# A change to a kernel

A Trainium2 kernel in raw Bass. Each change is traced through the code before it is run; then its result is given, and at the end why.

## The inputs

From the reference program:

~~~python
D_MODEL = 1024
BATCH = 1
SEQ = 1024
DEPTH = 2
DEC_BATCH = 8
DEC_SEQ = 8
PAST_LEN = 1024
PAGE_SIZE = 128
N_EVEN = (DEPTH + 1) // 2
N_ODD = DEPTH // 2
PLE_DIM = 256
D_FF = 4 * D_MODEL
HG_WIDTH = D_MODEL // 2
HG_HEADS = 4
HG_DK = HG_WIDTH // HG_HEADS
HG_DV = HG_DK
HG_CHUNK = 64
DA_WIDTH = D_MODEL - HG_WIDTH
DA_HEADS = 4
DA_DV = DA_WIDTH // DA_HEADS
DA_DH = DA_DV // 2
DA_QK = DA_HEADS * 2 * DA_DH
Q_BLOCK = 128
IN_SPLITS = [HG_WIDTH, 2 * HG_WIDTH, 3 * HG_WIDTH, 4 * HG_WIDTH,
             4 * HG_WIDTH + DA_QK, 4 * HG_WIDTH + 2 * DA_QK]
IN_COLS = 4 * HG_WIDTH + 2 * DA_QK + DA_WIDTH
RW_HEAD = 64
RW_HEADS = D_MODEL // RW_HEAD
RW_DECAY_LORA = 64
RW_A_LORA = 64
RW_V_LORA = 32
RW_GATE_LORA = 160
ALPHA = (2.0 * DEPTH) ** 0.25
BETA = (8.0 * DEPTH) ** -0.25
LN_EPS = 1e-5
RMS_EPS = 1e-6
GN_EPS = 64e-5
F_MIN = 1e-30
NEG_BIG = -1e30
kernel_name = 'hybrid_hgrn2_diffattn_rwkv7_step'
~~~

The reference program's inputs, by name, type and shape:

~~~text
x_prompt: float32 [1, 1024, 1024]
x_sample: float32 [8, 8, 1024]
cache_k: float32 [1, 80, 128, 4, 2, 64]
cache_v: float32 [1, 80, 128, 4, 128]
state_hgrn: float32 [1, 8, 4, 128, 128]
state_wkv: float32 [1, 8, 16, 64, 64]
state_shift: float32 [1, 8, 1024]
page_table: int32 [8, 8]
p_prompt: float32 [2, 1, 1024, 256]
p_sample: float32 [2, 8, 8, 256]
w_in_even: float32 [1, 1024, 3584]
w_out_even: float32 [1, 1024, 1024]
hg_lb_logits: float32 [1, 512]
hg_norm_g: float32 [1, 128]
da_lam_q1: float32 [1, 64]
da_lam_k1: float32 [1, 64]
da_lam_q2: float32 [1, 64]
da_lam_k2: float32 [1, 64]
da_norm_g: float32 [1, 128]
rw_mix: float32 [1, 6, 1024]
rw_w_r: float32 [1, 1024, 1024]
rw_w_k: float32 [1, 1024, 1024]
rw_w_v: float32 [1, 1024, 1024]
rw_w_o: float32 [1, 1024, 1024]
rw_w0: float32 [1, 1024]
rw_w1: float32 [1, 1024, 64]
rw_w2: float32 [1, 64, 1024]
rw_a0: float32 [1, 1024]
rw_a1: float32 [1, 1024, 64]
rw_a2: float32 [1, 64, 1024]
rw_v0: float32 [0, 1024]
rw_v1: float32 [0, 1024, 32]
rw_v2: float32 [0, 32, 1024]
rw_g1: float32 [1, 1024, 160]
rw_g2: float32 [1, 160, 1024]
rw_k_k: float32 [1, 1024]
rw_k_a: float32 [1, 1024]
rw_r_k: float32 [1, 16, 64]
rw_lnx_g: float32 [1, 1024]
rw_lnx_b: float32 [1, 1024]
ln1_g: float32 [2, 1024]
ln1_b: float32 [2, 1024]
ln2_g: float32 [2, 1024]
ln2_b: float32 [2, 1024]
mlp_up: float32 [2, 1024, 4096]
mlp_down: float32 [2, 4096, 1024]
ple_proj: float32 [2, 256, 1024]
ple_gate: float32 [2, 1024, 1024]
~~~

## The kernel

This version passes the check below. Parts that the changes do not touch are left out, as marked.

~~~python
import math
from contextlib import ExitStack
import concourse.bass as bass
from concourse import mybir
F32 = mybir.dt.float32
F32R = mybir.dt.float32r
BF16 = mybir.dt.bfloat16
I32 = mybir.dt.int32
ALU = mybir.AluOpType
ACT = mybir.ActivationFunctionType
AX = mybir.AxisListType
P = 128
D = 1024
KT = D // P
TP = 1024
NSEQ, LSEQ = 8, 8
TS = NSEQ * LSEQ
T = TP + TS
BLKS = TP // P
HEADS = 4
FF = 4 * D
PLE = 256
PAGES = 8
PAGE = 128
ALPHA = 4.0 ** 0.25
LAM_INIT = 0.8 - 0.6
SPANS = [(0, 512), (512, 512), (1024, TS)]
CUTS = [(0, 364), (364, 364), (728, 360)]
SLOTS = 6
BANK = 512
NEG = -1e30
LEVELS = 7
KV_SLOTS = 5
CH = 64
NCH = TP // CH
RWL = 6
STAGES = {
# ... lines 38 to 43 left out
def before(stage, count):
    total = 0
    for name, sizes in STAGES.items():
        if name == stage:
            return total
        total += count(name, *sizes)
def in_slot(stage, slot, units):
    slots = SLOTS if stage == "in" else 2
    return len(range(slot, units, slots)) if slot < slots else 0
def unit(stage, i, u):
    _, _, per = STAGES[stage]
    slots = SLOTS if stage == "in" else 2
    slot = u % slots
    base = before(stage, lambda s, t, j, n: t * in_slot(s, slot, n))
    return slot, i * in_slot(stage, slot, per) + (base + u // slots)
def job(stage, i, j):
    _, per, _ = STAGES[stage]
    q = j % 2
    in_trip = len(range(q, per, 2))
    base = before(stage, lambda s, t, n, u: t * len(range(q, n, 2)))
    return q, i * in_trip + (base + j // 2), i * per + (before(stage, lambda s, t, n, u: t * n) + j)
def halved(stage, i, j):
    _, per, _ = STAGES[stage]
    base = before(stage, lambda s, t, n, u: 0 if s in ("in", "lora") else t * n)
    return i * per + (base + j)
SPLITS = ("out", "norm0", "norm1", "pt0", "r", "k", "v", "rout", "norm2", "norm3", "pt1")
def split_base(name):
    return sum(2 if n.startswith("pt") else KT for n in SPLITS[:SPLITS.index(name)])
def p1_at(lv, h):
    return 3 * lv + h + 2 if lv < 3 else 2 * lv + h + 4
def x_at(lv, h):
    return 3 * lv + h - 1 if lv < 3 else 2 * lv + h + 1
def trunk_program(nc, a, o):
    with ExitStack() as ctx:
        def sb(name, cols, dt=F32, rows=P):
            return ctx.enter_context(nc.sbuf_tensor(name, [rows, cols], dt))
        def sem(name):
            return ctx.enter_context(nc.semaphore(name))
        xa = sb("xa", KT * T)
        with ExitStack() as views:
            x_hi, x_lo, h_hi, h_lo = (views.enter_context(nc.sbuf_tensor(n, [P, KT * T], F32R))
                                      for n in ("x_hi", "x_lo", "h_hi", "h_lo"))
            wparts = views.enter_context(nc.sbuf_tensor("wparts", [P, SLOTS * 1024], F32R))
        big = sb("big", 32 * T)
        ring = sb("ring", SLOTS * 1024)
# ... lines 89 to 102 left out
        lora2 = sb("lora2", 3 * P)
        pages = ctx.enter_context(nc.sbuf_tensor("pages", [1, NSEQ * PAGES], I32))
        ps = ctx.enter_context(nc.psum_tensor("ps", [P, 8 * BANK], F32))
        EPS_LN, EPS_RMS, EPS_GN, TEN_LN2, NLAM, LAMC = (cst[:, n:n + 1] for n in range(6))
        def xs(t, k, lo=0, n=T):
            return t[:, k * T + lo:k * T + lo + n]
        def blocks(t, width=P):
            return t[:, 0:BLKS * width].rearrange("p (n c) -> p n c", c=width)
        def carve(start, sizes, of=None):
            of = big if of is None else of
            got, at = {}, start
            for name, cols in sizes:
                got[name] = of[:, at:at + cols]
                at += cols
            return got
# ... lines 118 to 146 left out
        rows4 = [big[:, (28 + n) * T:(29 + n) * T] for n in range(4)]
        w = carve(8 * T, [("KK", T), ("R", T), ("K", T), ("SA", T), ("V", T), ("BON", T),
                          ("LW", T), ("C", T), ("EPP", T), ("EP", T), ("RN", T),
                          ("QT", T), ("BONC", T), ("ROWS3", 3 * T)])
        w.update(carve(21 * T, [("VTK", T), ("BTK", T), ("KTK", T)]))
        w.update(carve(28 * T, [("G", 17 * 256)]))
        w.update(carve(17 * T, [("SQ", T), ("GT", T)]))
# ... lines 154 to 188 left out
        (sg_ok, sg_tr, sg_rows, shift_stored, xm_ok, xm_used, lora_ok, rw_masks, rkv_land, lora2_land, g2_land, ws_land,
         rw_mm, rw_dve, rw_act, rw_tr, rw_trc, gr_done, gr_used, pool_made, akv_done, tb_ok,
         p1_done, p1_ok, x_done, x_ok, xtr_done, xtr_ok, tu_done, tu_ok, mhq_done, mhq_ok,
         rkv_used, ws_tr, ws_ok, bum_ok, st_mm, st_ok, sst_mm, y_done,
         so_tr, ev_ok, wkv_stored, gn_mm, gn_act, rw_out, y_tr, y_rows, y_stored) = (
            sem(n) for n in (
            "sg_ok sg_tr sg_rows shift_stored xm_ok xm_used lora_ok rw_masks rkv_land lora2_land g2_land ws_land "
            "rw_mm rw_dve rw_act rw_tr rw_trc gr_done gr_used pool_made akv_done tb_ok "
            "p1_done p1_ok x_done x_ok xtr_done xtr_ok tu_done tu_ok mhq_done mhq_ok "
            "rkv_used ws_tr ws_ok bum_ok st_mm st_ok sst_mm y_done "
            "sot_tr ev_ok wkv_stored gn_mm gn_act rw_out y_tr y_rows y_stored").split())
        scratch = nc.dram_tensor("rkv_scratch", [3, KT, P, T], F32, kind="Internal").ap()
        def pset(q, lo=0, n=T, r0=0, r1=P):
            return ps[r0:r1, q * 3 * BANK + lo:q * 3 * BANK + lo + n]
        def pieces(q, r0=0, r1=P):
            two = ps[r0:r1, q * 3 * BANK:(q * 3 + 2) * BANK].rearrange("p (b c) -> p b c", c=BANK)[:, :, 0:364]
            return [(two, 0, 728), (ps[r0:r1, (q * 3 + 2) * BANK:(q * 3 + 2) * BANK + 360], 728, 360)]
        def like(t, lo):
            return t if lo else t.rearrange("p (b c) -> p b c", c=364)
        def bank(b, n=BANK, lo=0, r0=0, r1=P):
            return ps[r0:r1, b * BANK + lo:b * BANK + lo + n]
        def kv_slot(n):
            s = n % KV_SLOTS
            at = s * 1024 if s < 3 else KT * T + (s - 3) * 1024
            return (e["KV"] if s < 3 else big)[:, at:at + 1024]
# ... lines 214 to 230 left out
        def _(sp):
# ... lines 232 to 247 left out
            def load_unit(stage, i, u, src, kt=KT, width=P):
                slot, used = unit(stage, i, u)
                sp.wait_ge(w_used[slot], used + 1)
                dst = ring[:, slot * 1024:slot * 1024 + kt * width].rearrange("p (k c) -> p k c", c=width)
                sp.dma_start(dst, src.rearrange("(k p) c -> p k c", p=P)).then_inc(w_land[slot], 16)
            def load_in(i, jobs):
                for j in jobs:
                    part = (0, 1, 3, 2, 4, 5, 6)[j]
                    load_unit("in", i, j, a["w_in_even"][0][:, bass.ds(i * P + part * 512, P)])
            def load_s0(i):
                if not isinstance(i, int) or i:
                    sp.wait_ge(attn_done, i)
                sp.dma_start(e["S0"].rearrange("p (b v) -> p b v", v=P),
                             a["state_hgrn"][0][:, bass.ds(i, 1)].rearrange("b a k v -> k (a b) v")
                             ).then_inc(s0_land, 16)
            def load_kv(i):
                load_pages(sp, i, 0, kv_land)
# ... lines 265 to 273 left out
            def load_square(stage, src):
                with sp.Fori(0, STAGES[stage][0]) as i:
                    for j in range(4):
                        load_unit(stage, i, j, src[:, bass.ds(i * 512 + j * P, P)])
# ... lines 278 to 283 left out
                                  a["mlp_down"][layer][bass.ds(i * 1024, 1024), j * P:(j + 1) * P])
                sp.wait_ge(ln_acc, 2 * layer + 2)
                sp.dma_start(pl["ROWS"][:, 0:BLKS * PLE].rearrange("p (n c) -> p n c", c=PLE),
                             a["p_prompt"][layer, 0].rearrange("(n p) c -> p n c", p=P)).then_inc(p_land, 16)
                sp.dma_start(pl["ROWS"][0:TS, BLKS * PLE:9 * PLE],
                             a["p_sample"][layer].rearrange("b t c -> (b t) c")).then_inc(p_land, 16)
                with sp.Fori(0, 4) as i:
                    for j in range(2):
                        cols = bass.ds(i * 256 + j * P, P)
                        load_unit(f"ple{layer}", i, 2 * j, a["ple_gate"][layer][:, cols])
                        load_unit(f"ple{layer}", i, 2 * j + 1, a["ple_proj"][layer][:, cols], kt=2)
            load_square("out", a["w_out_even"][0])
            load_mlp(0)
            sp.wait_ge(ple_ct, 2 + KT)
            load_unit("lora", 0, 0, a["rw_w1"][0], width=64)
            load_unit("lora", 0, 1, a["rw_a1"][0], width=64)
            load_unit("lora", 0, 2, a["rw_g1"][0][:, 0:P])
            load_unit("lora", 0, 3, a["rw_g1"][0][:, P:160], width=32)
            for name in "rkv":
                load_square(name, a["rw_w_" + name][0])
            def load_lora(n):
                sp.dma_start(lora2[0:64, 0:P], a["rw_w2"][0][:, bass.ds(n * P, P)]).then_inc(lora2_land, 16)
                sp.dma_start(lora2[64:P, 0:P], a["rw_a2"][0][:, bass.ds(n * P, P)]).then_inc(lora2_land, 16)
            def load_core(n):
                for m, name in ((1, "K"), (0, "R"), (2, "V")):
                    sp.dma_start(w[name], scratch[m, bass.ds(n, 1)].rearrange("a p t -> p (a t)")).then_inc(rkv_land, 16)
            def load_gate(n):
                sp.dma_start(lora2[:, P:2 * P], a["rw_g2"][0][0:P, bass.ds(n * P, P)]).then_inc(g2_land, 16)
                sp.dma_start(lora2[0:32, 2 * P:3 * P], a["rw_g2"][0][P:160, bass.ds(n * P, P)]).then_inc(g2_land, 16)
            def load_states(n):
                sp.dma_start(w["WS"].rearrange("p (b c) -> p b c", c=CH),
                             a["state_wkv"][0][:, bass.ds(n * 2, 2)].rearrange("b a v k -> (a v) b k")
                             ).then_inc(ws_land, 16)
            for n in range(4):
                sp.wait_ge(rkv_st[n], 16 + 16 * 6)
            sp.wait_ge(xm_used, 6)
            sp.wait_ge(rw_masks, 1)
            load_lora(0)
            load_core(0)
            load_states(0)
            with sp.Fori(0, KT - 1) as i:
                sp.wait_ge(rw_mm, i * 4 + 2)
                load_lora(i + 1)
                sp.wait_ge(rkv_used, i + 1)
                sp.wait_ge(pool_made, i * 3 + 2)
                load_core(i + 1)
                sp.wait_ge(ws_tr, i + 1)
                load_gate(i)
                load_states(i + 1)
            sp.wait_ge(rkv_used, KT)
            load_gate(KT - 1)
            sp.wait_ge(rw_out, KT)
            load_square("rout", a["rw_w_o"][0])
            load_mlp(1)
            for b in range(9):
                n = P if b < BLKS else TS
                dst = o["y_prompt"][0][b * P:(b + 1) * P, :] if b < BLKS else \
                    o["y_sample"].rearrange("b t c -> (b t) c")
                sp.wait_ge(y_rows, b + 1)
                sp.dma_start(dst, yout[0:n, b * D:(b + 1) * D]).then_inc(y_stored, 16)
            sp.wait_ge(y_stored, 9 * 16)
            sp.wait_ge(shift_stored, 2 * 16)
            sp.wait_ge(kv_stored, HEADS * 4 * 16)
            sp.wait_ge(hg_stored, HEADS * 2 * 16)
            sp.wait_ge(wkv_stored, KT * 2 * 16)
        @block.gpsimd
        def _(pool):
            def fill(t, value):
                pool.drain()
                pool.memset(t, value)
            def keep(t, pattern, base, cm, fill=0.0):
                pool.drain()
                pool.affine_select(out=t, in_=t, compare_op=ALU.is_ge, fill=fill, base=base,
                                   pattern=pattern, channel_multiplier=cm)
            def eye(t, n=P):
                fill(t, 1.0)
                keep(t, [[-1, n]], 0, 1)
                keep(t, [[1, n]], 0, -1)
            eye(ident[:, :])
            fill(ones[:, :], 1.0)
            fill(headones[:, :], 0.0)
            pool.drain()
            fill(headones[0:64, 0:64], 1.0)
            fill(headones[64:P, 64:P], 1.0)
            eye(ist[0:64, :], 64)
            eye(ist[64:P, :], 64)
            fill(causal[:, :], 0.0)
            keep(causal[:, :], [[-1, P]], 0, 1, NEG)
            fill(newmask[:, :], 0.0)
            for r in (0, 64):
                nm = newmask[r:r + 64, :]
                keep(nm, [[-1, 64]], 0, 1, NEG)
                keep(nm, [[8, 8], [0, 8]], 7, -1, NEG)
            for col, v in ((EPS_LN, 1e-5), (EPS_RMS, 1e-6), (EPS_GN, 64e-5), (TEN_LN2, 10 * math.log(2.0))):
                fill(col, v)
            fill(bmask, 1.0)
            for r in (0, 64):
                keep(bmask[r:r + 64], [[-8, 8]], 0, 1)
                keep(bmask[r:r + 64], [[8, 8]], 7, -1)
# ... lines 383 to 416 left out
            def norm_sums(n):
                for k in range(1, KT, 2):
                    pool.wait_ge(ln_sq, 8 * n + k + 1)
                    pool.tensor_tensor(ln[f"SQ{k}"], ln[f"SQ{k}"], ln[f"SQ{k - 1}"], ALU.add)
                    pool.drain().then_inc(ln_sqsum, 1)
# ... lines 422 to 460 left out
            def spread(dst, src):
                return pool.tensor_tensor(dst.rearrange("p (b c) -> p b c", c=CH),
                                          src.unsqueeze(1).broadcast_to([P, NSEQ, CH]),
                                          bmask.unsqueeze(2).broadcast_to([P, NSEQ, CH]), ALU.mult)
            def exponent(n):
                pool.wait_ge(rw_dve, n * 8 + 3)
                pool.tensor_tensor(w["EPP"], w["C"], w["LW"], ALU.subtract)
                pool.drain().then_inc(pool_made, 1)
            def chunks(n, p=None):
                pool.wait_ge(rw_dve, n * 8 + 8)
                if p is not None:
                    pool.wait_ge(y_done, p + 1)
                    pool.sem_inc(passed, 1)
# ... lines 474 to 478 left out
                spread(w["VM"], w["VTK"][:, 1024:1088])
                if p is not None:
                    pool.wait_ge(rw_out, p + 1)
                    pool.sem_inc(passed, 1)
                pool.tensor_scalar(w["BONC"], w["BON"], cur[:, 5:6], None, ALU.add)
                pool.drain().then_inc(pool_made, 1)
            def states(i):
                pool.wait_ge(tu_done, i * 3 + 3)
                spread(w["BTM"], w["BTK"][:, 1024:1088])
                pool.wait_ge(tu_ok, i * 3 + 3)
                spread(w["UM"], w["G"][:, 4096 + 2 * CH:4096 + 3 * CH])
                pool.drain().then_inc(bum_ok, 1)
                pool.wait_ge(ev_ok, i * 3 + 3)
                so = w["SO"].rearrange("p (b c) -> p b c", c=CH)
                pool.dma_start(o["wkv_sample"][0][:, bass.ds(i * 2, 2)].rearrange("b a v k -> (a v) b k"),
                               so[:, 0:8, :]).then_inc(wkv_stored, 16)
                pool.dma_start(o["wkv_prompt"][0, 0, bass.ds(i * 2, 2)].rearrange("a v k -> (a v) k"),
                               so[:, 8, :]).then_inc(wkv_stored, 16)
# ... lines 497 to 507 left out
        def _(act):
            def f(out, in_, func, **kw):
                return act.activation(out, in_, func, **kw)
# ... lines 511 to 521 left out
            def rsqrt_mean(dst, src, n, eps):
                f(dst, src, ACT.Ln, scale=1.0 / n, bias=eps)
                act.drain()
                return f(dst, dst, ACT.Exp, scale=-0.5)
            def by_block(dst, q):
                f(dst[:, 0:1024], pset(q, 0, 1024), ACT.Copy)
                return f(dst[0:TS, 1024:1152], pset(q, 1024, P, 0, TS), ACT.Copy)
# ... lines 529 to 533 left out
                def job_is_done(j):
                    q, used, n = job("in", i, j)
                    act.wait_ge(job_done, n + 1)
                    return q
# ... lines 538 to 616 left out
            def norm(n, src, dst, g, b):
                for k in range(KT):
                    act.wait_ge(ln_xc, 8 * n + k + 1)
                    f(ln[f"SQ{k}"], xs(src, k), ACT.Square).then_inc(ln_sq, 1)
                act.wait_ge(ln_var, n + 1)
                rsqrt_mean(ln["RSTD"], pset(1), D, EPS_LN).then_inc(ln_rstd, 1)
                for k in range(KT):
                    act.wait_ge(ln_y, 8 * n + k + 1)
                    f(xs(dst, k), xs(src, k), ACT.Identity, scale=par[:, g + k:g + k + 1],
                      bias=par[:, b + k:b + k + 1]).then_inc(ln_done, 1)
                    act.drain()
                    f(xs(x_hi if n % 2 == 0 else h_hi, k), xs(dst, k), ACT.Copy).then_inc(xhi_ok, 1)
            def split_w(stage, i, j, cols=1024):
                slot, used = unit(stage, i, j)
                act.wait_ge(w_land[slot], used * 16 + 16)
                act.wait_ge(job_done, job(stage, i, j)[2] - 1)
                f(w_hi[j % 2][:, 0:cols], ring[:, slot * 1024:slot * 1024 + cols], ACT.Copy).then_inc(whi_ok, 1)
            def square(stage):
                with act.Fori(0, 2) as i:
                    for j in range(4):
                        split_w(stage, i, j)
            def split_rhs(n, src):
                for k in range(KT):
                    f(xs((h_hi, r_hi)[n], k), xs(src, k), ACT.Copy).then_inc(xhi_ok, 1)
# ... lines 641 to 694 left out
            def evacuate(m, name, i, j):
                q, used, n = job(name, i, j)
                act.wait_ge(job_done, n + 1)
                act.wait_ge(rkv_st[j], 16 * i + 16 * (2 * m + 1))
                for src, lo, n in pieces(q):
                    last = f(like(rows4[j][:, lo:lo + n], lo), src, ACT.Copy)
                last.then_inc(job_free[q], 1)
                act.drain()
                act.dma_start(scratch[m, i * 4 + j],
                              rows4[j]).then_inc(rkv_st[j], 16)
# ... lines 705 to 718 left out
            def decay_in(n):
                act.wait_ge(rw_dve, n * 8 + 1)
                act.wait_ge(rw_mm, n * 4 + 1)
                f(w["LW"], bank(5, T), ACT.Sigmoid, bias=cur[:, 0:1]).then_inc(rw_act, 1)
            def rate_in(n):
                act.wait_ge(rw_mm, n * 4 + 2)
                f(w["SA"], bank(5, T), ACT.Sigmoid, bias=cur[:, 1:2]).then_inc(rw_act, 1)
            def key_square(n):
                act.wait_ge(rw_dve, n * 8 + 2)
                f(w["RN"], w["KK"], ACT.Square).then_inc(rw_act, 1)
            def key_log(n):
                act.wait_ge(rw_dve, n * 8 + 5)
                f(w["RN"], w["RN"], ACT.Ln)
            def exponents(n):
                f(w["RN"], w["RN"], ACT.Exp, scale=-0.5, bias=TEN_LN2).then_inc(rw_act, 1)
                act.wait_ge(pool_made, n * 3 + 1)
                f(w["EPP"], w["EPP"], ACT.Exp)
                f(w["EP"], w["C"], ACT.Exp)
                act.drain()
                f(w["C"], w["C"], ACT.Exp, scale=-1.0).then_inc(rw_act, 1)
            def centred():
                f(w["SQ"], bank(5, T), ACT.Square)
                f(w["YS"], bank(5, T), ACT.Copy).then_inc(gn_act, 1)
            def deviation(p):
                act.wait_ge(gn_mm, p * 3 + 2)
                rsqrt_mean(w["SQ"], bank(5, T), 64, EPS_GN).then_inc(gn_act, 1)
            def gate(p):
                act.wait_ge(gn_mm, p * 3 + 3)
                f(w["GT"], bank(5, T), ACT.Copy).then_inc(gn_act, 1)
            def chunks(n, p=None):
                act.wait_ge(gr_done, n * 5 + 3)
# ... lines 750 to 752 left out
                f(w["AA"][:, 2048:2112], bank(4, CH, 448), ACT.Copy).then_inc(rw_trc, 1)
                if p is not None:
                    act.wait_ge(gn_mm, p * 3 + 1)
                    centred()
                act.wait_ge(rw_tr, n * 4 + 1)
                f(w["VTK"][:, 0:1024], bank(0, 1024), ACT.Copy).then_inc(rw_trc, 1)
                act.wait_ge(rw_tr, n * 4 + 2)
                f(aa[:, :, :, 0:CH], bank(2, 1024).rearrange("p (n h c) -> p n h c", h=2, c=CH),
                  ACT.Copy).then_inc(rw_trc, 1)
                if p is not None:
                    deviation(p)
                act.wait_ge(akv_done, n + 1)
                for h in range(2):
                    f(aa[:, :, h, CH:P], bank(2 + h).rearrange("p (n c) -> p n c", c=CH), ACT.Copy)
                f(w["AA"][:, 2112:2176], bank(4, CH), ACT.Copy).then_inc(rw_trc, 1)
                if p is not None:
                    gate(p)
            def grow(i, lv, h):
                if lv < RWL - 1:
                    act.wait_ge(x_done, i * 10 + x_at(lv, h))
                    f(w["X"][:, h * 512:(h + 1) * 512], bank(2 + h), ACT.Copy).then_inc(x_ok, 1)
                act.wait_ge(xtr_done, i * 10 + (2 * lv - 1 + h))
                f(w["XT"][:, h * 512:(h + 1) * 512], bank(h), ACT.Copy).then_inc(xtr_ok, 1)
            def inverse(i, n=None):
                act.wait_ge(ws_tr, i + 1)
                f(w["ST0"], bank(5), ACT.Copy).then_inc(ws_ok, 1)
                for lv in range(1, RWL):
                    if lv < 3:
                        act.wait_ge(x_done, i * 10 + x_at(lv, -1))
                        f(w["X"][:, 1024:1088], bank(4, CH, CH), ACT.Copy)
                        f(w["XT"][:, 1024:1088], bank(4, CH, 2 * CH), ACT.Copy).then_inc(x_ok, 1)
                    grow(i, lv, 0)
                    grow(i, lv, 1)
                    if n is not None:
                        if lv == 1:
                            decay_in(n)
                        if lv == 2:
                            rate_in(n)
                            key_square(n)
                        if lv == 4:
                            key_log(n)
            def states(i, n=None):
# ... lines 795 to 797 left out
                f(g_tu[0], bank(2, 1024).rearrange("p (n m c) -> p n m c", m=2, c=CH), ACT.Copy).then_inc(tu_ok, 1)
                if n is not None:
                    exponents(n)
                for c in range(NCH):
# ... lines 802 to 812 left out
                act.wait_ge(so_tr, i * 2 + 2)
                if n is not None:
                    act.wait_ge(rw_dve, n * 8 + 8)
                f(w["SO"][:, 512:576], bank(6, CH), ACT.Copy).then_inc(ev_ok, 1)
# ... lines 817 to 829 left out
            states(KT - 1)
            act.wait_ge(gn_mm, 3 * KT - 2)
            centred()
            deviation(KT - 1)
# ... lines 834 to 848 left out
        def _(v):
            def tt(out, x, y, op):
                return v.tensor_tensor(out, x, y, op)
# ... lines 852 to 905 left out
                def halves(t, lv):
                    m, n = 1 << lv, (T if lv < 3 else TP)
                    r = t[:, 0:n].rearrange("p (n h m) -> p n h m", h=2, m=m)
                    return r[:, :, 0, :], r[:, :, 1, :], m, n // (2 * m)
# ... lines 910 to 1019 left out
            def split_w(stage, i, j, cols=1024):
                slot, used = unit(stage, i, j)
                v.wait_ge(whi_ok, halved(stage, i, j) + 1)
                tt(w_lo[j % 2][:, 0:cols], ring[:, slot * 1024:slot * 1024 + cols], w_hi[j % 2][:, 0:cols].bitcast(F32),
                   ALU.subtract).then_inc(w_used[slot], 1)
                v.drain().then_inc(wlo_ok, 1)
# ... lines 1026 to 1053 left out
                def low(k):
                    v.wait_ge(xhi_ok, split_base(f"norm{n}") + k + 1)
                    tt(xs(lo, k), xs(xa, k), xs(hi, k).bitcast(F32), ALU.subtract).then_inc(xlo_ok, 1)
# ... lines 1057 to 1062 left out
            def mlp(layer):
# ... lines 1064 to 1066 left out
                def trip(i, final):
                    v.drain().then_inc(hlo_ok, 1)
                    for j in range(1, 2 * KT + 1):
                        if j < 2 * KT:
                            split_w(stage, i, j)
                        elif not final:
                            split_w(stage, i + 1, 0)
                        t = j - 1
# ... lines 1075 to 1147 left out
                def low(k):
                    v.wait_ge(xhi_ok, split_base("rkv"[n]) + k + 1)
                    tt(xs(r_lo, k), xs(mixed[1], k), xs(r_hi, k).bitcast(F32), ALU.subtract).then_inc(xlo_ok, 1)
# ... lines 1151 to 1163 left out
            def cur_in(n, first=False):
                if not first:
                    v.wait_ge(pool_made, n * 3)
                    v.tensor_copy(cur[:, 9:10], cur[:, 4:5])
                    v.drain()
                v.tensor_copy(cur[:, 0:7].unsqueeze(2), par7[:, :, bass.ds(n, 1)])
                v.drain()
                v.tensor_scalar(cur[:, 7:8], cur[:, 3:4], -1.0, 1.0, ALU.mult, ALU.add)
                v.drain().then_inc(rw_dve, 1)
            def decay_sums(n):
                v.wait_ge(rkv_land, n * 48 + 48)
                v.tensor_scalar(w["KK"], w["K"], cur[:, 2:3], None, ALU.mult).then_inc(rw_dve, 1)
                v.wait_ge(rw_act, n * 5 + 1)
                v.tensor_scalar(w["LW"], w["LW"], -math.exp(-0.5), None, ALU.mult)
                v.drain()
                v.tensor_tensor_scan(w["C"], reset[:, :], w["LW"], 0.0, ALU.mult, ALU.add)
                v.drain().then_inc(rw_dve, 1)
            def keys(n):
                v.wait_ge(rw_act, n * 5 + 2)
                v.tensor_scalar(w["EP"], w["SA"], cur[:, 3:4], cur[:, 7:8], ALU.mult, ALU.add)
                v.drain()
                tt(w["K"], w["K"], w["EP"], ALU.mult).then_inc(rw_dve, 1)
                v.wait_ge(rw_mm, n * 4 + 3)
                v.tensor_scalar(w["RN"], bank(5, T), 1e-24, 2.0 ** 20, ALU.max, ALU.mult).then_inc(rw_dve, 1)
            def bonus_in(n):
                v.drain()
                v.wait_ge(pool_made, n * 3 + 1)
                v.scalar_tensor_tensor(out=w["LW"], in0=w["R"], scalar=cur[:, 6:7], in1=w["K"],
                                       op0=ALU.mult, op1=ALU.mult).then_inc(rw_dve, 1)
            def bonus(n):
                v.wait_ge(rw_mm, n * 4 + 4)
                tt(w["BON"], bank(5, T), w["V"], ALU.mult).then_inc(rw_dve, 1)
            def rows_a(n):
                v.drain()
                v.wait_ge(rw_act, n * 5 + 4)
                tt(w["RN"], w["KK"], w["RN"], ALU.mult)
                v.drain()
                v.wait_ge(rw_act, n * 5 + 5)
                v.scalar_tensor_tensor(out=w["KK"], in0=w["RN"], scalar=-1.0, in1=w["EPP"],
                                       op0=ALU.mult, op1=ALU.mult)
            def rows_b():
                v.drain()
                tt(w["SA"], w["RN"], w["SA"], ALU.mult)
                v.drain()
                tt(w["SA"], w["SA"], w["C"], ALU.mult)
            def rows_rk():
                v.drain()
                tt(w["R"], w["R"], w["EP"], ALU.mult)
                v.tensor_copy(small[:, 64:80], w["EP"][:, CH - 1:TP:CH])
                v.tensor_copy(small[:, 80:88], w["EP"][:, TP + 7:T:LSEQ])
                tt(w["K"], w["K"], w["C"], ALU.mult)
                v.drain().then_inc(rw_dve, 1)
            halves_ = lambda t: t.rearrange("p (n c) -> p n c", c=CH)
            g17 = w["G"].rearrange("p (n c) -> p n c", c=256)[:, :, 0:CH]
            def gram_mask(n, done, bk, at, cols):
                v.wait_ge(gr_done, n * 5 + done)
                mk, k = (smask, 2) if cols == 256 else (gmask, 4)
                tt(w["G"][:, at:at + cols].rearrange("p (n c) -> p n c", c=P),
                   bank(bk, cols).rearrange("p (n c) -> p n c", c=P),
                   mk.unsqueeze(1).broadcast_to([P, k, P]), ALU.mult).then_inc(gr_used, 1)
            def level_mask(i, lv, h):
                v.wait_ge(p1_done, i * 15 + p1_at(lv, h))
                lm = lmask[:, lv * CH:(lv + 1) * CH]
                dst = w["P1" if lv else "X"]
                if h < 0:
                    tt(dst[:, 1024:1088], bank(4, CH), lm, ALU.mult).then_inc(p1_ok, 1)
                else:
                    tt(halves_(dst[:, h * 512:(h + 1) * 512]), halves_(bank(h)),
                       lm.unsqueeze(1).broadcast_to([P, BLKS, CH]), ALU.mult).then_inc(p1_ok, 1)
            def chunks(n, p=None):
                for done, blk in ((1, 0), (2, 2), (3, 8), (4, 4), (5, 6)):
                    if blk == 8:
                        gram_mask(n, done, 4, 4096, 256)
                    else:
                        for h in range(2):
                            gram_mask(n, done, 2 * h + blk // 2 % 2, h * 2048 + blk * 256, 512)
                v.tensor_copy(small[:, 40:64], small[:, 64:88])
                v.drain()
                tt(g17, g17, ist[:, :].unsqueeze(1).broadcast_to([P, 17, CH]), ALU.add)
                v.drain().then_inc(p1_ok, 1)
                tt(halves_(w["XT"]), g17, umask.unsqueeze(1).broadcast_to([P, 17, CH]), ALU.mult)
                for h in (-1, 0, 1):
                    level_mask(n, 0, h)
                if p is not None:
                    v.wait_ge(gn_act, p * 3 + 2)
                    tt(w["YS"], w["YS"], w["SQ"], ALU.mult)
                    v.drain()
                    v.scalar_tensor_tensor(out=w["YS"], in0=w["YS"], scalar=cur[:, 9:10], in1=w["BONC"],
                                           op0=ALU.mult, op1=ALU.add)
                    v.drain()
                    v.wait_ge(gn_act, p * 3 + 3)
                    tt(xa[:, bass.ds(p * T, T)], w["YS"], w["GT"], ALU.mult).then_inc(rw_out, 1)
                v.wait_ge(rw_tr, n * 4 + 3)
                v.tensor_copy(w["BTK"][:, 0:1024], bank(5, 1024)).then_inc(tb_ok, 1)
                v.wait_ge(rw_tr, n * 4 + 4)
                v.tensor_copy(w["KTK"][:, 0:1024], bank(5, 1024)).then_inc(tb_ok, 1)
            def inverse(i, n=None):
                for lv in range(1, RWL):
                    for h in ((-1, 0, 1) if lv < 3 else (0, 1)):
                        level_mask(i, lv, h)
                    if n is not None:
                        if lv == 1:
                            cur_in(n)
                        if lv == 2:
                            decay_sums(n)
                        if lv == 3:
                            keys(n)
                        if lv == 4:
                            bonus_in(n)
            def states(i, n=None):
                v.wait_ge(tu_done, i * 3 + 3)
                v.tensor_copy(w["G"][:, 2048:4096].rearrange("p (n m r c) -> p n m r c", m=2, r=2, c=CH)[:, :, :, 0],
                              bank(0, 1024).rearrange("p (n m c) -> p n m c", m=2, c=CH)).then_inc(tu_ok, 1)
                v.wait_ge(mhq_done, i * 4 + 1)
                tt(halves_(w["MT"]), halves_(bank(2, 1024)), ist[:, :].unsqueeze(1).broadcast_to([P, NCH, CH]),
                   ALU.add).then_inc(mhq_ok, 1)
                if n is not None:
                    bonus(n)
                    rows_a(n)
                v.wait_ge(pool_made, i * 3 + 2)
                v.wait_ge(mhq_done, i * 4 + 3)
                tt(w["QT"][:, 0:TP], bank(2, 1024), w["QT"][:, 0:TP], ALU.add).then_inc(mhq_ok, 1)
                v.wait_ge(mhq_done, i * 4 + 4)
                tt(w["QT"][:, TP:T], bank(6, TS), w["QT"][:, TP:T], ALU.add)
                tt(halves_(w["MTS"]), halves_(bank(4)), ist[:, :].unsqueeze(1).broadcast_to([P, NSEQ, CH]),
                   ALU.add).then_inc(mhq_ok, 1)
                if n is not None:
                    rows_b()
                v.wait_ge(sst_mm, i + 1)
                tt(halves_(w["SN"]), halves_(bank(5)), small[:, 56:64].unsqueeze(2).broadcast_to([P, NSEQ, CH]),
                   ALU.mult).then_inc(mhq_ok, 1)
                if n is not None:
                    rows_rk()
            cur_in(0, True)
            decay_sums(0)
            keys(0)
            bonus_in(0)
            bonus(0)
            rows_a(0)
            rows_b()
            rows_rk()
            chunks(0)
            with v.Fori(0, KT - 1) as i:
                inverse(i, i + 1)
                states(i, i + 1)
# ... lines 1309 to 1312 left out
            v.tensor_copy(cur[:, 9:10], cur[:, 4:5])
            v.wait_ge(gn_act, 3 * KT - 1)
            tt(w["YS"], w["YS"], w["SQ"], ALU.mult)
            v.drain()
            v.scalar_tensor_tensor(out=w["YS"], in0=w["YS"], scalar=cur[:, 9:10], in1=w["BONC"],
                                   op0=ALU.mult, op1=ALU.add)
            v.drain()
            v.wait_ge(gn_act, 3 * KT)
            tt(w["YS"], w["YS"], w["GT"], ALU.mult).then_inc(rw_out, 1)
            residual("rout", lo8, xa, r_hi, r_lo)
# ... lines 1323 to 1330 left out
        def _(pe):
            def mm(out, lhsT, rhs, start=True, stop=True):
                return pe.matmul(out, lhsT, rhs, start=start, stop=stop, skip_group_check=True)
            def warm(b, n):
                for _ in range(n):
                    mm(bank(b, P), ones[:, :], ident[:, :])
# ... lines 1337 to 1369 left out
            def project_rows(stage, i, j, u, lhs):
                q, used, _ = job(stage, i, j)
                pe.wait_ge(job_free[q], used + 1)
                slot, before_ = unit(stage, i, u)
                pe.wait_ge(w_land[slot], before_ * 16 + 16)
                for b in range(9):
                    n = P if b < BLKS else TS
                    for k in range(KT):
                        last = mm(pset(q, b * P, P, 0, n), xs(lhs, k, b * P, n),
                                  ring[:, slot * 1024 + k * P:slot * 1024 + (k + 1) * P], k == 0, k == KT - 1)
                last.then_inc(w_used[slot], 1)
                pe.drain().then_inc(job_done, 1)
            def wide(q, lhsT, rhs, start=True, stop=True):
                for lo, n in SPANS:
                    last = mm(pset(q, lo, n), lhsT, rhs[:, lo:lo + n], start, stop)
                return last
            def rows_of(q, src):
                for b in range(9):
                    n = P if b < BLKS else TS
                    last = pe.transpose(pset(q, b * P, P, 0, n), src[:, b * P:b * P + n], ident[:, :])
                return last
# ... lines 1391 to 1447 left out
                def scores(qb):
                    if qb:
                        pe.wait_ge(probs_ok, i * 8 + qb)
                    n = (qb + 1) * P
                    for c, bk in ((0, 3), (1, 6)):
                        rows = slice(64 * c, 64 * c + 64)
                        for lo in range(0, n, BANK):
                            m = min(BANK, n - lo)
                            last = mm(bank(bk, m, lo), e["DQ"][rows, qb * P:(qb + 1) * P], e["DK"][rows, lo:lo + m])
                    last.then_inc(qk_done, 1)
# ... lines 1458 to 1477 left out
                def landed(n):
                    s = n % KV_SLOTS
                    per = len(range(s, 16, KV_SLOTS))
                    for land in (kv_land[s], kv_odd_land[s]):
                        pe.wait_ge(land, i * (64 * per) + 64 * (n // KV_SLOTS + 1))
                    return kv_slot(n)
# ... lines 1484 to 1532 left out
            def square(stage, hi, lo, read=None):
                def split(k):
                    pe.wait_ge(xlo_ok, split_base(stage) + k + 1)
                for t in range(KT):
                    dense(stage, t // 4, t % 4, hi, lo, ready=None if t else split, read=read if t == KT - 1 else None)
            def norm(n):
                pe.wait_ge(ln_acc, n + 1)
                wide(0, ones[:, :], accum).then_inc(ln_mean, 1)
                for p in range(KT // 2):
                    pe.wait_ge(ln_sqsum, 4 * n + p + 1)
                    last = wide(1, ones[:, :], ln[f"SQ{2 * p + 1}"], p == 0, p == KT // 2 - 1)
                last.then_inc(ln_var, 1)
                if n % 2:
                    pe.wait_ge(ln_done, 8 * n + 8)
            def mlp(layer):
                with pe.Fori(0, 4) as i:
                    def normed(k):
                        pe.wait_ge(xlo_ok, split_base(f"norm{2 * layer}") + k + 1)
                    def squared(k):
                        if k in (0, KT - 1):
                            pe.wait_ge(hlo_ok, i * 9 + (36 * layer + (8 if k == 0 else 9)))
# ... lines 1554 to 1595 left out
            def hold(semaphore, value):
                pe.wait_ge(semaphore, value)
                pe.sem_inc(passed, 1)
            def mm64(out, r, lhsT, rhs, start=True):
                return mm(out, lhsT[r:r + 64], rhs[r:r + 64], start, True)
            def wide5(lhsT, rhs, start=True, stop=True):
                for lo, n in SPANS:
                    last = mm(bank(5, n, lo), lhsT, rhs[:, lo:lo + n], start, stop)
                return last
            def out64(b, lo, r, n=CH):
                return bank(b, n, lo, r, r + 64)
            def at_(h, b, kind):
                return w["G"][:, (h * BLKS + b) * 256 + kind * CH:(h * BLKS + b) * 256 + (kind + 1) * CH]
            def gs_(kind):
                return at_(2, 0, kind)
            def xc(name, h, b):
                return w[name][:, h * 512 + b * CH:h * 512 + (b + 1) * CH]
            def xs_(name):
                return w[name][:, 1024:1088]
            def hc(name, h, b):
                return w[name][:, b * P + 64 * h:b * P + 64 * h + 64]
            def ch(t, b, width=CH):
                return t[:, b * width:(b + 1) * width]
            def lora_w(n):
                pe.wait_ge(lora2_land, n * 32 + 32)
                wide5(lora2[0:64, 0:P], hid_wa[0:64, :]).then_inc(rw_mm, 1)
            def lora_a(n):
                pe.wait_ge(rw_act, n * 5 + 1)
                wide5(lora2[64:P, 0:P], hid_wa[64:P, :]).then_inc(rw_mm, 1)
            def key_norm(n):
                pe.wait_ge(rw_act, n * 5 + 3)
                wide5(headones[:, :], w["RN"]).then_inc(rw_mm, 1)
            def bonus(n):
                pe.wait_ge(rw_dve, n * 8 + 6)
                wide5(headones[:, :], w["LW"]).then_inc(rw_mm, 1)
            def states_in(i):
                hold(ws_land, i * 16 + 16)
                hold(tb_ok, i * 2 + 2)
                for b in range(NSEQ):
                    for h in range(2):
                        r = 64 * h
                        last = mm64(out64(5, b * CH, r), r, ch(w["WS"], b), ident[:, r:r + 64])
                last.then_inc(ws_tr, 1)
            ar2 = big[:, 8 * T:10 * T].rearrange("p (m t) -> p m t", m=2)
            bks = (w["SA"], w["K"])
            def gram(blk):
                for m in range(2):
                    for h, q in ((0, 0), (1, 1), (0, 1), (1, 0)):
                        c, at = blk * P + q * CH, blk % 2 * 256 + m * P
                        last = mm64(out64(2 * h + blk // 2 % 2, at, 64 * q, P).rearrange("p (r t) -> p r t", r=2),
                                    64 * h, bks[m][:, c:c + CH], ar2[:, :, c:c + CH])
                return last
            def gram_sample():
                for m in range(2):
                    for r in (0, 64):
                        mm64(out64(4, m * P, r, P).rearrange("p (r t) -> p r t", r=2), r,
                             bks[m][:, TP:T], ar2[:, :, TP:T])
                for n, name in enumerate(("V", "SA", "K", "KK")):
                    for r in (0, 64):
                        last = mm64(out64(4, 256 + n * CH, r), r, w[name][:, TP:T], ident[:, r:r + 64])
                return last
            def rows_to(b0, src):
                for b in range(BLKS):
                    last = pe.transpose(bank(b0 + b // 4, P, b % 4 * P), src[:, b * P:(b + 1) * P], ident[:, :])
                return last
            def p1(lv, h):
                for b in range(BLKS):
                    for q in (0, 64):
                        last = mm64(out64(h, b * CH, q), q, at_(h, b, 0), xc("X", h, b) if lv else ist)
                last.then_inc(p1_done, 1)
            def p1_sample(lv):
                for r in (0, 64):
                    last = mm64(out64(4, 0, r), r, gs_(0), xs_("X") if lv else ist)
                last.then_inc(p1_done, 1)
            def gate(p):
                pe.wait_ge(g2_land, p * 32 + 32)
                for lo, n in SPANS:
                    mm(bank(5, n, lo), lora2[:, P:2 * P], hid_g1[:, lo:lo + n], True, False)
                    last = mm(bank(5, n, lo), lora2[0:32, 2 * P:3 * P], hid_g2[0:32, lo:lo + n], False, True)
                last.then_inc(gn_mm, 1)
            def chunks(n, p=None):
                hold(rw_dve, n * 8 + 8)
                if p is not None:
                    hold(ev_ok, p * 3 + 1)
                for blk in range(4):
                    last = gram(blk)
                    if blk % 2:
                        last.then_inc(gr_done, 1)
                if p is not None:
                    hold(ev_ok, p * 3 + 3)
                gram_sample().then_inc(gr_done, 1)
                if p is not None:
                    wide5(headcent[:, :], w["YS"]).then_inc(gn_mm, 1)
                for blk in range(4, BLKS):
                    if blk % 2 == 0:
                        hold(gr_used, n * 9 + blk - 2)
                    last = gram(blk)
                    if blk % 2:
                        last.then_inc(gr_done, 1)
                pe.wait_ge(gr_used, n * 9 + 8)
                rows_to(0, w["V"]).then_inc(rw_tr, 1)
                pe.wait_ge(gr_used, n * 9 + 9)
                rows_to(2, w["KK"]).then_inc(rw_tr, 1)
                if p is not None:
                    pe.wait_ge(gn_act, p * 3 + 1)
                    wide5(headones[:, :], w["SQ"]).then_inc(gn_mm, 1)
                hold(p1_ok, n * 16 + 1)
                hold(rw_trc, n * 4 + 2)
                p1_sample(0)
                p1(0, 0)
                p1(0, 1)
                hold(rw_trc, n * 4 + 3)
                for h in range(2):
                    for b in range(BLKS):
                        for q in (0, 64):
                            mm64(out64(2 + h, b * CH, q), q, at_(h, b, 2), hc("VTK", h, b))
                hold(p1_ok, n * 16 + 2)
                for r in (0, 64):
                    last = mm64(out64(4, 0, r), r, gs_(2), xs_("VTK"))
                last.then_inc(akv_done, 1)
                if p is not None:
                    pe.wait_ge(gn_act, p * 3 + 2)
                    gate(p)
                    pe.wait_ge(gn_act, p * 3 + 3)
                rows_to(5, w["SA"]).then_inc(rw_tr, 1)
                pe.wait_ge(tb_ok, n * 2 + 1)
                rows_to(5, w["K"]).then_inc(rw_tr, 1)
                pe.drain().then_inc(rkv_used, 1)
            def grow(i, lv, h):
                hold(p1_ok, i * 16 + (1 + p1_at(lv, h)))
                if lv < RWL - 1:
                    for b in range(BLKS):
                        for q in (0, 64):
                            last = mm64(out64(2 + h, b * CH, q), q, xc("XT", h, b), xc("P1", h, b))
                    last.then_inc(x_done, 1)
                for b in range(BLKS):
                    for q in (0, 64):
                        last = mm64(out64(h, b * CH, q), q, xc("P1", h, b), xc("XT", h, b))
                last.then_inc(xtr_done, 1)
            def grow_sample(i, lv):
                hold(p1_ok, i * 16 + (1 + p1_at(lv, -1)))
                for r in (0, 64):
                    mm64(out64(4, CH, r), r, xs_("XT"), xs_("P1"))
                for r in (0, 64):
                    last = mm64(out64(4, 2 * CH, r), r, xs_("P1"), xs_("XT"))
                last.then_inc(x_done, 1)
            def inverse(i, n=None):
                for lv in range(1, RWL):
                    if lv == 1:
                        hold(rw_trc, i * 4 + 4)
                    if lv < 3:
                        if lv == 2:
                            hold(x_ok, i * 10 + x_at(1, -1))
                        p1_sample(lv)
                    for h in range(2):
                        if lv == 1:
                            hold(p1_ok, i * 16 + (1 + p1_at(0, h)))
                        else:
                            hold(x_ok, i * 10 + x_at(lv - 1, h))
                            hold(xtr_ok, i * 10 + (2 * lv - 3 + h))
                        p1(lv, h)
                    if lv == 1:
                        states_in(i)
                    if n is not None:
                        if lv == 2:
                            lora_a(n)
                        if lv == 3:
                            key_norm(n)
                    if lv < 3:
                        grow_sample(i, lv)
                    grow(i, lv, 0)
                    if lv == 1 and n is not None:
                        pe.wait_ge(ws_ok, i + 1)
                        lora_w(n)
                    grow(i, lv, 1)
            def y_part(h, b):
                for q in range(2):
                    mm64(out64(2 + q, b * CH, 64 * h), 64 * q, hc("VTK", h, b), at_(h, b, 3), b == 0)
                for q in range(2):
                    mm64(out64(2 + q, b * CH, 64 * h), 64 * q, at_(h, b, 2), at_(h, b, 1), False)
            def y_state(c):
                for h in range(2):
                    last = mm64(out64(2 + c % 2, c // 2 * CH, 64 * h), 64 * h, ch(w["S"], c),
                                w["QT"][:, c % 2 * 512 + c // 2 * CH:c % 2 * 512 + (c // 2 + 1) * CH], False)
                return last
            def beside_scan(i, n, c):
# ... lines 1782 to 1787 left out
                elif c == 3:
                    if n is not None:
                        hold(rw_dve, n * 8 + 7)
                    hold(bum_ok, i + 1)
# ... lines 1792 to 1801 left out
                elif c == 8:
                    for r in (0, 64):
                        mm64(out64(5, 0, r, 512), r, xs_("KTK"), w["VM"])
                    for r in (0, 64):
                        mm64(out64(5, 0, r, 512), r, xs_("BTK"), w["UM"], False)
                elif c == 9:
                    for r in (0, 64):
# ... lines 1809 to 1836 left out
            def states(i, n=None):
# ... lines 1838 to 1841 left out
                for h in range(2):
# ... lines 1843 to 1847 left out
                    last.then_inc(tu_done, 1)
                if n is not None:
                    bonus(n)
                hold(tu_ok, i * 3 + 3)
                for h in range(2):
                    for b in range(BLKS):
                        for q in range(2):
                            last = mm64(out64(2 + q, b * CH, 64 * h), 64 * q, at_(h, b, 0), hc("BTK", h, b))
                last.then_inc(mhq_done, 1)
                for h in range(2):
                    for b in range(BLKS):
                        for q in range(2):
                            mm64(out64(q, b * CH, 64 * h), 64 * q, hc("KTK", h, b), hc("VTK", h, b), b == 0)
                        for q in range(2):
                            last = mm64(out64(q, b * CH, 64 * h), 64 * q, hc("BTK", h, b), at_(h, b, 2), False)
                last.then_inc(mhq_done, 1)
                hold(mhq_ok, i * 4 + 1)
# ... lines 1865 to 1888 left out
            pe.wait_ge(ev_ok, 3 * KT)
            wide5(headcent[:, :], w["YS"]).then_inc(gn_mm, 1)
            pe.wait_ge(gn_act, 3 * KT - 2)
            wide5(headones[:, :], w["SQ"]).then_inc(gn_mm, 1)
            pe.wait_ge(gn_act, 3 * KT - 1)
            gate(KT - 1)
            pe.wait_ge(rw_out, KT)
# ... lines 1896 to 1906 left out
INPUTS = ["x_prompt", "x_sample", "cache_k", "cache_v", "state_hgrn", "state_wkv", "state_shift", "page_table",
# ... lines 1908 to 1913 left out
OUTPUTS = [("y_prompt", (1, TP, D)), ("y_sample", (NSEQ, LSEQ, D)),
# ... lines 1915 to 1919 left out
def kernel(**inputs):
# ... lines 1921 to 1926 left out
    for name in INPUTS:
        v = _np.ascontiguousarray(inputs[name])
        arrays["in_" + name] = v
        ins[name] = nc.dram_tensor("in_" + name, v.shape, _mybir.dt.from_np(v.dtype), kind="ExternalInput").ap()
    for name, shape in OUTPUTS:
        outs[name] = nc.dram_tensor("out_" + name, shape, F32, kind="ExternalOutput").ap()
# ... lines 1933 to 1936 left out
~~~

## The check

Each version is built for the chip and then run in the instruction-level simulator with its race detector on. The run must end, and the outputs must be finite and agree with the reference within bounds. A version can fail by a data race, a semaphore race, a deadlock, NaN or inf, wrong values, a read of memory that it has not written, or a refusal by the build. The simulator fills memory that was never written with NaN and refuses most reads of bytes that still belong to an earlier tile.

## Change 1, to the kernel above

~~~diff
--- before.py
+++ after.py
@@ -1244,6 +1244,10 @@
                 tt(halves_(w["XT"]), g17, umask.unsqueeze(1).broadcast_to([P, 17, CH]), ALU.mult)
                 for h in (-1, 0, 1):
                     level_mask(n, 0, h)
+                v.wait_ge(rw_tr, n * 4 + 3)
+                v.tensor_copy(w["BTK"][:, 0:1024], bank(5, 1024)).then_inc(tb_ok, 1)
+                v.wait_ge(rw_tr, n * 4 + 4)
+                v.tensor_copy(w["KTK"][:, 0:1024], bank(5, 1024)).then_inc(tb_ok, 1)
                 if p is not None:
                     v.wait_ge(gn_act, p * 3 + 2)
                     tt(w["YS"], w["YS"], w["SQ"], ALU.mult)
@@ -1253,10 +1257,6 @@
                     v.drain()
                     v.wait_ge(gn_act, p * 3 + 3)
                     tt(xa[:, bass.ds(p * T, T)], w["YS"], w["GT"], ALU.mult).then_inc(rw_out, 1)
-                v.wait_ge(rw_tr, n * 4 + 3)
-                v.tensor_copy(w["BTK"][:, 0:1024], bank(5, 1024)).then_inc(tb_ok, 1)
-                v.wait_ge(rw_tr, n * 4 + 4)
-                v.tensor_copy(w["KTK"][:, 0:1024], bank(5, 1024)).then_inc(tb_ok, 1)
             def inverse(i, n=None):
                 for lv in range(1, RWL):
                     for h in ((-1, 0, 1) if lv < 3 else (0, 1)):
@@ -1704,6 +1704,11 @@
                 p1_sample(0)
                 p1(0, 0)
                 p1(0, 1)
+                if p is not None:
+                    pe.wait_ge(gn_act, p * 3 + 2)
+                rows_to(5, w["SA"]).then_inc(rw_tr, 1)
+                pe.wait_ge(tb_ok, n * 2 + 1)
+                rows_to(5, w["K"]).then_inc(rw_tr, 1)
                 hold(rw_trc, n * 4 + 3)
                 for h in range(2):
                     for b in range(BLKS):
@@ -1713,14 +1718,11 @@
                 for r in (0, 64):
                     last = mm64(out64(4, 0, r), r, gs_(2), xs_("VTK"))
                 last.then_inc(akv_done, 1)
+                pe.drain().then_inc(rkv_used, 1)
                 if p is not None:
-                    pe.wait_ge(gn_act, p * 3 + 2)
+                    pe.wait_ge(tb_ok, n * 2 + 2)
                     gate(p)
                     pe.wait_ge(gn_act, p * 3 + 3)
-                rows_to(5, w["SA"]).then_inc(rw_tr, 1)
-                pe.wait_ge(tb_ok, n * 2 + 1)
-                rows_to(5, w["K"]).then_inc(rw_tr, 1)
-                pe.drain().then_inc(rkv_used, 1)
             def grow(i, lv, h):
                 hold(p1_ok, i * 16 + (1 + p1_at(lv, h)))
                 if lv < RWL - 1:
~~~

### Trace

1. The hunks in order.
 - DVE `chunks`, added: the waits on `rw_tr` n*4+3 and n*4+4, with the BTK and KTK copies out of `bank(5, 1024)` (banks 5 and 6), now precede the YS/GT block. Each increments `tb_ok`.
 - DVE `chunks`, removed: the same four lines after that block.
 - PE `chunks`, added: a wait on `gn_act` p*3+2, then both `rows_to(5, ...)` with the `tb_ok` n*2+1 wait, after `p1(0, 1)`.
 - PE `chunks`, tail: `pe.drain().then_inc(rkv_used, 1)` moves ahead of `gate(p)`. The wait before `gate` becomes `tb_ok` n*2+2. The wait on `gn_act` p*3+3 now ends the function.

2. DVE order, n=0: after the three `level_mask` calls, DVE waits for `rw_tr` 3. Those masks need `p1_done` from `p1_sample(0)`, `p1(0,0)` and `p1(0,1)`, which PE issues before the moved transposes. PE sends SA (`rw_tr` 3), DVE copies (`tb_ok` 1), PE sends K (`rw_tr` 4), DVE copies (`tb_ok` 2). There is no cycle.

3. With n=1, p=0, PE waits for `gn_act` 2. ACT's `deviation(0)` provides it and needs `gn_mm` 2, sent by `wide5(headones, SQ)` earlier on PE, plus `rw_tr` 5 and 6, also earlier. ACT then waits for `akv_done` 2. PE reaches that after `tb_ok` 3, and DVE gives `tb_ok` 3 without needing ACT's gate. Only afterwards does DVE wait for `gn_act` 2 and 3. The waits close for n=7, p=6 in the same way, with `gn_act` 20 and 21 and `tb_ok` 15 and 16.

4. Is bank 5 overwritten while still read? Deviation's read ends before `gn_act` p*3+2, so the SA transpose is safe. K waits for the BTK copy. `gate` writes banks 5 to 7 after `tb_ok` n*2+2, thus after the KTK copy. The final `gn_act` p*3+3 keeps `states_in` behind ACT's GT copy. All four handovers have a wait.

5. Could the earlier BTK/KTK writes destroy YS, which DVE reads afterwards? YS's address is among the left-out lines, as are three lines of ACT `chunks`. BTK and KTK lie at 22T and 23T; SQ, GT and BONC at 17T, 18T and 20T, so those three are disjoint. For YS the printed lines show no overlap, and no verdict rests on it.

6. What does `rkv_used` release? In the SP loop, `sp.wait_ge(rkv_used, i + 1)` leads to `load_core(i + 1)`, which overwrites K, R and V. The drain still follows every gram and transpose of those buffers, so that release holds.

7. There is a second user: after the loop, `sp.wait_ge(rkv_used, KT)` is followed by `load_gate(KT - 1)`. It writes `lora2[:, P:2 * P]` and `lora2[0:32, 2 * P:3 * P]`. Who still reads them? `gate(p)` does, as lhsT of its matmuls. The eighth `rkv_used` comes from the chunks of n=7, where p=6. Previously `gate(6)` stood before that drain, so its reads were finished.

8. Now PE drains, `rkv_used` becomes 8, and only then does PE wait for `tb_ok` 16 and run `gate(6)`. SP meanwhile passes `rkv_used` 8 and issues `load_gate(7)` with no other wait. `gate(6)` waits for `g2_land` 6*32+32=224, which only says the weights of head pair 6 arrived. Nothing orders the new DMA write after the reads of `lora2`. This is an unprotected write after read.

9. Inside the loop, is it closed? `load_gate(i)` waits for `ws_tr` i+1, sent by `states_in(i)` in `inverse(i)`, behind the `gate(i-1)` of chunks(i) on PE. MATMULs start and complete in program order, as the Trainium skill's TensorE page states, so trips 0, 3 and 6 are safe. Only the last load is exposed.

10. Does `g2_land` suffer too? `load_gate(6)` and `load_gate(7)` can be in flight together before the 224 wait, so increments of the later pair could count toward it. The Trainium skill's DMA page warns of exactly this for two DMAs sharing one semaphore. In practice the first pair was issued well before, in trip 6.

11. Weighing: no deadlock was found, and the bank-5 handovers hold. The unordered DMA into `lora2` against `gate(6)`'s operand reads exists on every schedule; the semaphore ambiguity has the same root and ranks second. The forecast is a data race on `lora2` near the end of the RWKV stage.

Verdict before the run: it fails with a data race (chance of passing: 6 in 100).

### Result

The version failed with a data race.

~~~text
RaceCondition: Single-core race (core 0)
WRITE(lora2) without proper synchronization with prior op WRITE(lora2) that updates g2_land to 208, but this WRITE only waited on g2_land >= 192. Both are SDMA packets (numbered per (queue, engine) ring, over the whole run, in the order their producers registered them): prior is packets on HWDGE queue of SP (qSPDynamicHW) engines 0,1,2,3,4,5,6,7,8,9,10,11,12,13,14,15 (#488 on engine 0); current is packets on HWDGE queue of SP (qSPDynamicHW) engines 0,1,2,3,4,5,6,7,8,9,10,11,12,13,14,15 (#491 on engine 0): same ring (engine 0), but no packet from #488 up to (not including) #491 carries DMB or W [cut]
Prior Instruction I-2678 :  SP DMACopy out=[dt.float32@lora2_set+128:[[384, 128], [1, 128]], R64[SP_bcreg0_lo:SP_bcreg0_hi]] in=[dt.float32@in_rw_g2_set:R[SP_tmp_2676][[1024, 128], [1, 128]], R64[SP_bcreg0_lo:SP_bcreg0_hi]] queue=qSPDynamicHW mode=Copy oob_is_err=True cce_op=AluOpType.bypass single_packet=False ant_dge_precooked=True  update:S[g2_land]+=16
Current Instruction I-2694 :  SP DMACopy wait:S[rkv_used]>=8 out=[dt.float32@lora2_set+128:[[384, 128], [1, 128]]] in=[dt.float32@in_rw_g2_set+896:[[1024, 128], [1, 128]]] queue=qSPDynamicHW mode=Copy oob_is_err=True cce_op=AluOpType.bypass single_packet=False ant_dge_precooked=True  update:S[g2_land]+=16
~~~

## Trying a fix

Steps 8 and 10 found it: current I-2694, `load_gate(7)`, waits for `rkv_used` 8 and inherits only `g2_land` 192, while prior I-2678, from `load_gate(6)`, brings 208. SP needs `gate(6)`, which waited for 224: `gn_mm` 21. That keeps the drain early. The message is cut.

~~~diff
--- before.py
+++ after.py
@@ -332,4 +332,5 @@
                 load_states(i + 1)
             sp.wait_ge(rkv_used, KT)
+            sp.wait_ge(gn_mm, 3 * KT - 3)
             load_gate(KT - 1)
             sp.wait_ge(rw_out, KT)
~~~

Each `gate(p)` brings `gn_mm` to 3p+3, so 21 means that `gate(6)` has read `lora2` after its wait for 224. Increment 22 follows 21 through `gn_act` 21, so the count is sound. `gate(6)` does not need the last load, so no cycle arises. The remaining risk is a second fault hidden by the first: YS's address is left out, and an overlap with BTK or KTK would give wrong values. Chance of passing: 85 in 100.

The patched version passed the check.

The run confirms that the wait for `gn_mm` 21 closes the reported race, and the matching outputs show no harm from the YS address that the forecast left open; the patched version was not run on a chip. The patch cures the fault. It gives up only the chance that `load_gate(7)` overlaps `gate(6)`, while `load_core` keeps the early release. The `rkv_used` wait beside it is now redundant, since that drain precedes `gate(6)` on PE.

## Why change 1 failed

The rule is that a buffer may be reloaded only once the earlier write to it has landed and its last reader is done. Where a wait counts one DMA's increments on a semaphore and not a later DMA's, the later increments must be ordered after that wait or after the increments that it counts; the two DMAs of one `load_gate` need no wait between them, since they write different bytes and `gate` waits for both. Before the change, `gate(6)` with its `g2_land` wait stood in front of the drain that gives the eighth `rkv_used`, so one wait on SP covered both. A chip would be exposed too: the Trainium skill's DMA page says that one DMA's write is ordered after another's only by a wait on the first one's completion semaphore, and nothing holds the new write back until the matmuls of `gate(6)` have read `lora2`.

The trace in hindsight. The forecast was right. Steps 7 and 8 decided it. The simulator reported another pair from the same early release: the `load_gate(6)` write against the `load_gate(7)` write. Step 10 had seen that both could be in flight, and step 11 ranked it second behind the write after read. The message confirms that nothing orders these two writes, but not that they overlapped in time or which pair would hurt a chip first. Step 5 left open whether the left-out address of YS overlaps BTK or KTK, and said so; the patched version passing with the same early copies settles that doubt for the simulator. The patched version has neither of the two faults.

To carry over. When a completion signal moves earlier on one engine, list every wait on that semaphore, those after the loop included, and check which other waits and reads each waiter had been relying on through it; here a release named for K, R and V also guarded `lora2`.
